# Filler matmuls on the tensor engine in the opening phase, around the first modulation pass and before the index projections

A Trainium2 kernel in raw Bass, reviewed for correctness before it was run.

## The reference

~~~python
import math
import jax, jax.numpy as jnp
from jax import lax
import numpy as np
D_MODEL = 1024
BATCH = 1
SEQ = 512
DEPTH = 1
HG_HEADS = 4
HG_KDIM = 128
HG_VDIM = 128
HG_WIDTH = HG_HEADS * HG_VDIM
HG_FDIM = HG_HEADS * HG_KDIM
HG_CHUNK = 64
ATT_HEADS = 4
ATT_HEAD_DIM = 128
ATT_WIDTH = ATT_HEADS * ATT_HEAD_DIM
IDX_HEADS = 8
IDX_DIM = 64
INDEX_TOPK_MAX = 256
QUERY_BLOCK = 128
D_MIX = HG_WIDTH + ATT_WIDTH
ROPE_THETA = 500000.0
ROPE_FRACTION = 4
D_FF = -(-8 * D_MODEL // (3 * 256)) * 256
N_MOD = 6
EPS = 1e-6
IN_SIZES = (HG_FDIM, HG_FDIM, HG_WIDTH, HG_WIDTH,
            ATT_WIDTH, ATT_WIDTH, ATT_WIDTH,
            IDX_HEADS * IDX_DIM, IDX_DIM, IDX_HEADS)
D_IN = sum(IN_SIZES)
kernel_name = "hymba_hgrn2_dsa_block"
def rmsnorm(x, gain):
    xf = x.astype(jnp.float32)
    y = xf * lax.rsqrt(jnp.mean(xf * xf, axis=-1, keepdims=True) + EPS)
    return (y * gain.astype(jnp.float32)).astype(x.dtype)
def layernorm(x, w, b):
    xf = x.astype(jnp.float32)
    mu = jnp.mean(xf, axis=-1, keepdims=True)
    var = jnp.mean(jnp.square(xf - mu), axis=-1, keepdims=True)
    y = (xf - mu) * lax.rsqrt(var + EPS)
    return (y * w.astype(jnp.float32) + b.astype(jnp.float32)).astype(x.dtype)
def partial_rope(x, positions):
    d = x.shape[-1]
    rot = d // ROPE_FRACTION
    half = rot // 2
    inv_freq = ROPE_THETA ** (-jnp.arange(half, dtype=jnp.float32) / half)
    ang = positions.astype(jnp.float32)[..., None] * inv_freq
    cos = jnp.cos(ang)[:, :, None, :]
    sin = jnp.sin(ang)[:, :, None, :]
    xf = x.astype(jnp.float32)
    x1, x2, xp = xf[..., :half], xf[..., half:rot], xf[..., rot:]
    out = jnp.concatenate([x1 * cos - x2 * sin, x2 * cos + x1 * sin, xp], axis=-1)
    return out.astype(x.dtype)
def hgrn2_mixer(q, f_raw, i, g_out, lower_bound, out_norm):
    B, T, _ = q.shape
    nc = T // HG_CHUNK
    dt = q.dtype
    qf = jax.nn.silu(q.astype(jnp.float32)) * HG_KDIM ** -0.5
    f = lower_bound + (1.0 - lower_bound) * jax.nn.sigmoid(f_raw.astype(jnp.float32))
    k = 1.0 - f
    logf = jnp.log(f)
    def chunks(a, d):
        return a.reshape(B, nc, HG_CHUNK, HG_HEADS, d).transpose(1, 0, 3, 2, 4)
    qc, kc = chunks(qf, HG_KDIM), chunks(k, HG_KDIM)
    gc = jnp.cumsum(chunks(logf, HG_KDIM), axis=3)
    vc = chunks(i.astype(jnp.float32), HG_VDIM)
    causal = jnp.tril(jnp.ones((HG_CHUNK, HG_CHUNK), dtype=bool))
    def step(S, inp):
        qb, kb, vb, gb = inp
        o_inter = jnp.einsum('bhtk,bhkv->bhtv', qb * jnp.exp(gb), S)
        diff = gb[:, :, :, None, :] - gb[:, :, None, :, :]
        decay = jnp.exp(jnp.where(causal[None, None, :, :, None], diff, -jnp.inf))
        A = jnp.einsum('bhtk,bhsk,bhtsk->bhts', qb, kb, decay)
        o_intra = jnp.einsum('bhts,bhsv->bhtv', A, vb)
        g_last = gb[:, :, -1]
        S_new = jnp.exp(g_last)[..., None] * S + jnp.einsum(
            'bhsk,bhsv->bhkv', kb * jnp.exp(g_last[:, :, None, :] - gb), vb)
        return S_new, o_inter + o_intra
    S0 = jnp.zeros((B, HG_HEADS, HG_KDIM, HG_VDIM), jnp.float32)
    _, o = lax.scan(step, S0, (qc, kc, vc, gc))
    o = o.transpose(1, 0, 3, 2, 4).reshape(B, T, HG_HEADS, HG_VDIM)
    o = o * lax.rsqrt(jnp.mean(o * o, axis=-1, keepdims=True) + EPS)
    o = o * out_norm.astype(jnp.float32).reshape(HG_HEADS, HG_VDIM)
    o = o.reshape(B, T, HG_WIDTH) * jax.nn.silu(g_out.astype(jnp.float32))
    return o.astype(dt)
def dsa_mixer(q, k, v, q_idx, k_idx, w_idx, positions, k_norm_w, k_norm_b):
    B, T, _ = q.shape
    topk = min(INDEX_TOPK_MAX, T // 4)
    nb = T // QUERY_BLOCK
    q = partial_rope(q.reshape(B, T, ATT_HEADS, ATT_HEAD_DIM), positions)
    k = partial_rope(k.reshape(B, T, ATT_HEADS, ATT_HEAD_DIM), positions)
    v = v.reshape(B, T, ATT_HEADS, ATT_HEAD_DIM)
    q_idx = partial_rope(q_idx.reshape(B, T, IDX_HEADS, IDX_DIM), positions)
    k_idx = layernorm(k_idx, k_norm_w, k_norm_b)
    k_idx = partial_rope(k_idx[:, :, None, :], positions)[:, :, 0, :]
    w_idx = w_idx * (IDX_HEADS ** -0.5 * IDX_DIM ** -0.5)
    key_pos = jnp.arange(T, dtype=jnp.int32)
    gather = jax.vmap(lambda a, ix: a[ix])
    scale = ATT_HEAD_DIM ** -0.5
    def to_blocks(a):
        return a.reshape(B, nb, QUERY_BLOCK, *a.shape[2:]).swapaxes(0, 1)
    def block(args):
        qi, wi, qb, tq = args
        s = jnp.einsum('bqhd,bsd->bqhs', qi, k_idx)
        score = jnp.einsum('bqh,bqhs->bqs', wi, jax.nn.relu(s)).astype(jnp.float32)
        score = jnp.where(key_pos[None, None, :] <= tq[None, :, None], score, -jnp.inf)
        _, idx = lax.top_k(score, topk)
        valid = idx <= tq[None, :, None]
        ks = gather(k, idx)
        vs = gather(v, idx)
        logits = jnp.einsum('bqhd,bqkhd->bhqk', qb, ks).astype(jnp.float32) * scale
        logits = jnp.where(valid[:, None], logits, -jnp.inf)
        p = jax.nn.softmax(logits, axis=-1).astype(vs.dtype)
        return jnp.einsum('bhqk,bqkhd->bqhd', p, vs)
    o = lax.map(block, (to_blocks(q_idx), to_blocks(w_idx), to_blocks(q),
                        key_pos.reshape(nb, QUERY_BLOCK)))
    return o.swapaxes(0, 1).reshape(B, T, ATT_WIDTH)
def setup_inputs(seed: int = 0) -> dict:
    key = jax.random.key(seed)
    ks = jax.random.split(key, 20)
    nrm = lambda k, shape, s: jax.random.normal(k, shape, jnp.float32) * s
    gain = lambda k, shape: 1.0 + 0.02 * jax.random.normal(k, shape, jnp.float32)
    x = nrm(ks[0], (BATCH, SEQ, D_MODEL), 1.0)
    c = nrm(ks[1], (BATCH, D_MODEL), 1.0)
    positions = (jnp.arange(SEQ, dtype=jnp.int32)[None, :]
                 + jax.random.randint(ks[2], (BATCH, 1), 0, 4096, dtype=jnp.int32))
    return {
        "x": x,
        "c": c,
        "positions": positions,
        "w_ada": nrm(ks[3], (DEPTH, D_MODEL, N_MOD * D_MODEL), 0.5 * D_MODEL ** -0.5),
        "b_ada": nrm(ks[4], (DEPTH, N_MOD * D_MODEL), 0.01),
        "norm_pre_mix": gain(ks[5], (DEPTH, D_MODEL)),
        "norm_post_mix": gain(ks[6], (DEPTH, D_MODEL)),
        "norm_pre_ffn": gain(ks[7], (DEPTH, D_MODEL)),
        "norm_post_ffn": gain(ks[8], (DEPTH, D_MODEL)),
        "w_in": nrm(ks[9], (DEPTH, D_MODEL, D_IN), D_MODEL ** -0.5),
        "hgrn_lower_bound": nrm(ks[10], (DEPTH + 1, HG_FDIM), 1.0),
        "hgrn_out_norm": gain(ks[11], (DEPTH, HG_WIDTH)),
        "idx_k_norm_w": gain(ks[12], (DEPTH, IDX_DIM)),
        "idx_k_norm_b": nrm(ks[13], (DEPTH, IDX_DIM), 0.02),
        "w_out": nrm(ks[14], (DEPTH, D_MIX, D_MODEL), D_MIX ** -0.5),
        "w_ffn_in": nrm(ks[15], (DEPTH, D_MODEL, 2 * D_FF), D_MODEL ** -0.5),
        "w_ffn_out": nrm(ks[16], (DEPTH, D_FF, D_MODEL), D_FF ** -0.5),
    }
def reference(x, c, positions, w_ada, b_ada, norm_pre_mix, norm_post_mix, norm_pre_ffn,
              norm_post_ffn, w_in, hgrn_lower_bound, hgrn_out_norm, idx_k_norm_w, idx_k_norm_b,
              w_out, w_ffn_in, w_ffn_out):
    split_points = np.cumsum(IN_SIZES)[:-1].tolist()
    lb_all = jnp.cumsum(jax.nn.softmax(hgrn_lower_bound.astype(jnp.float32), axis=0), axis=0)
    for layer in range(DEPTH):
        mod = jax.nn.silu(c) @ w_ada[layer] + b_ada[layer]
        sh_m, sc_m, gt_m, sh_f, sc_f, gt_f = [m[:, None, :] for m in jnp.split(mod, N_MOD, axis=-1)]
        h = rmsnorm(x, norm_pre_mix[layer]) * (1.0 + sc_m) + sh_m
        proj = h @ w_in[layer]
        (hq, hf, hi, hg, aq, ak, av, iq, ik, iw) = jnp.split(proj, split_points, axis=-1)
        o_hg = hgrn2_mixer(hq, hf, hi, hg, lb_all[layer], hgrn_out_norm[layer])
        o_att = dsa_mixer(aq, ak, av, iq, ik, iw, positions,
                          idx_k_norm_w[layer], idx_k_norm_b[layer])
        y = jnp.concatenate([o_hg, o_att], axis=-1) @ w_out[layer]
        x = x + gt_m * rmsnorm(y, norm_post_mix[layer])
        h = rmsnorm(x, norm_pre_ffn[layer]) * (1.0 + sc_f) + sh_f
        gate, up = jnp.split(h @ w_ffn_in[layer], 2, axis=-1)
        y = (jax.nn.silu(gate) * up) @ w_ffn_out[layer]
        x = x + gt_f * rmsnorm(y, norm_post_ffn[layer])
    return x
_drawn_inputs = setup_inputs
def setup_inputs(seed=0):
    import zlib
    import numpy as np
    out = dict(_drawn_inputs(seed))
    spreads = {}
    factors = {'b_ada': 3.092,
     'norm_pre_mix': 4.832,
     'norm_post_mix': 8.0,
     'norm_pre_ffn': 22.583,
     'norm_post_ffn': 35.699,
     'hgrn_out_norm': 8.0,
     'idx_k_norm_w': 8.0,
     'idx_k_norm_b': 8.0}
    for name, (base, spread) in spreads.items():
        noise = np.random.default_rng([zlib.crc32(name.encode()), seed]).standard_normal(out[name].shape)
        drawn = base * np.exp(spread * noise) if base else spread * noise
        out[name] = __import__('jax').numpy.asarray(drawn.astype(out[name].dtype))
    for name, factor in factors.items():
        out[name] = (out[name] * factor).astype(out[name].dtype)
    return out
~~~

## The kernel before

This version passed the check below.

Parts that the change does not touch are left out, as marked.

~~~python
from contextlib import ExitStack
import numpy as np
import concourse.bass as bass
from concourse import mybir
P = 128
D_MODEL = 1024
SEQ = 512
HG_HEADS = 4
ATT_HEADS = 4
HEAD = 128
IDX_HEADS = 8
IDX_DIM = 64
TOPK = min(256, SEQ // 4)
D_FF = -(-8 * D_MODEL // (3 * 256)) * 256
ROPE_THETA = 500000.0
EPS = 1e-6
KT = D_MODEL // P
TT = SEQ // P
FT = D_FF // P
COL_Q, COL_F, COL_I, COL_G = 0, 512, 1024, 1536
COL_AQ, COL_AK, COL_AV, COL_IQ, COL_IK = 2048, 2560, 3072, 3584, 4096
IK_COLS = IDX_DIM + IDX_HEADS
D_IN = COL_IK + IK_COLS
G_HG, G_ATT, G_OUT, G_FIN, G_FOUT = 8, 24, 36, 44, 88
N_GROUPS = G_FOUT + FT
U_HG, U_ATT, U_OUT, U_FIN, U_FOUT = (2, 2, 2, 2), (6, 6, 6), (10, 10, 10, 6), (12, 12, 12, 8), (23, 23, 23, 19)
ADA_COLS = 512
START_ADA = KT
SUM_LOADS, SUMS = 12, 24
IDX_COLS = IDX_HEADS * IDX_DIM + IK_COLS
IDX_ORDER = (4, 0, 1, 2, 3)
LEVELS = 10
LEVEL_STEPS = (0, 5, 3, 5, 2, 4, 4, 3, 3, 2)
LEVEL_ROUNDS = ((0,), (), (1, 2), (), (3, 4), (5,), (6,), (7, 8), (9,), (10, 11))
PARTNER_HEAD = [(r + 16) % 32 for r in range(32)]
ROUNDS = TOPK // 8
NEG = -1e30
TAKEN = -3e38
C_BADA, C_PRE_MIX, C_PRE_FFN, C_ONORM, C_LB = 0, 48, 56, 64, 68
N_PRM = 76
def build(nc, x, c, positions, w_ada, b_ada, norm_pre_mix, norm_post_mix, norm_pre_ffn, norm_post_ffn, w_in,
          hgrn_lower_bound, hgrn_out_norm, idx_k_norm_w, idx_k_norm_b, w_out, w_ffn_in, w_ffn_out, rope_const, out):
    f32, f32r, u32, i32 = mybir.dt.float32, mybir.dt.float32r, mybir.dt.uint32, mybir.dt.int32
    ALU, ACT = mybir.AluOpType, mybir.ActivationFunctionType
    ds = bass.ds
    ctx = ExitStack()
    with ctx:
        def sb(name, cols, dt=f32, parts=P):
            return ctx.enter_context(nc.sbuf_tensor(name, [parts, cols], dt))
        def sem(name):
            return ctx.enter_context(nc.semaphore(name))
# ... lines 52 to 66 left out
        block_masks = sb("block_masks", 6 * 32)
        ident = sb("ident", P)
        ones = sb("ones", P)
        dup = sb("dup", P)
        swap_idx = sb("swap_idx", P)
# ... lines 72 to 125 left out
        ps = [ctx.enter_context(nc.psum_tensor(f"ps{b}", [P, SEQ], f32)) for b in range(8)]
# ... lines 127 to 176 left out
        def _(sp):
# ... lines 178 to 183 left out
            def load_start_ada(n):
                pair, half = n // 2, n % 2
                slot = start_slot[n].rearrange("p (k n) -> p k n", k=4)
                for a, col in enumerate((0, D_MODEL)):
                    sp.dma_start(slot[:, :, a * 2 * P:(a + 1) * 2 * P],
                                 w_ada[0].rearrange("(k p) n -> p k n", p=P)[
                                     :, 4 * half:4 * half + 4, col + pair * 2 * P:col + (pair + 1) * 2 * P]
                                 ).then_inc(start_loaded[n], 16)
            def load_idx(k):
# ... lines 193 to 305 left out
            def load_fin(i):
                for u, (tile, half) in enumerate(((0, 0), (0, 1), (1, 0), (1, 1))):
                    wait_apart(lo_ok, i * 4 + (G_FIN - 3 + u))
                    load_cols(w_ffn_in, i * 256 + (half * D_FF + tile * P), P, u)
            with sp.Fori(0, KT) as i:
                load_fin(i)
# ... lines 312 to 330 left out
        def _(pool):
            steps = [0]
            def step(ins):
                steps[0] += 1
                ins.then_inc(const_step, 1)
                pool.wait_ge(const_step, steps[0])
            step(pool.memset(ones[:, :], 1.0))
            step(pool.memset(eps[:, :], EPS))
            step(pool.affine_select(out=ident[:, :], in_=ones[:, :], compare_op=ALU.is_equal, fill=0.0, base=0,
                                    pattern=[[-1, P]], channel_multiplier=1))
            step(pool.memset(silu_pad[:, :], 0.0))
            for half in range(2):
                step(pool.tensor_copy(dup[0:IDX_DIM, half * IDX_DIM:(half + 1) * IDX_DIM],
                                      ident[0:IDX_DIM, 0:IDX_DIM]))
            step(pool.memset(swap_idx[:, :], 0.0))
            for lo in range(2):
# ... lines 347 to 362 left out
            step(pool.memset(block_masks[0:32, 32:192], 1.0))
            step(pool.tensor_copy(block_masks[0:32, 0:32], ident[0:32, 0:32]))
            for m in range(5):
                level_mask(m)
# ... lines 367 to 377 left out
        def _(sc):
# ... lines 379 to 480 left out
            def hg_f(hh):
                if not (isinstance(hh, int) and hh == 0):
                    split_hi(2, hh + U_HG[2], hh * 4 + (G_HG - 1))
                sc.wait_ge(group_done, hh * 4 + (G_HG + 1))
                if not (isinstance(hh, int) and hh == 0):
                    sc.wait_ge(raw_taken, hh)
                sc.activation(f_, ps[1][:, :], ACT.Sigmoid).then_inc(f_sig, 1)
            def hg_q(hh):
                sc.wait_ge(group_done, hh * 4 + (G_HG + 2))
                sc.activation(q_sig, ps[0][:, :], ACT.Sigmoid)
                sc.activation(q_raw, ps[0][:, :], ACT.Copy).then_inc(q_ok, 1)
                if not (isinstance(hh, int) and hh == 0):
                    split_hi(3, hh + U_HG[3], hh * 4 + G_HG)
            def hg_i(hh):
# ... lines 495 to 581 left out
            with sc.Fori(0, HG_HEADS - 1) as h:
                hg_body(h, False)
            hg_body(HG_HEADS - 1, True)
            def split_x_hi(k):
                tile_k = slice(k * SEQ, (k + 1) * SEQ)
                sc.activation(h_hi[:, tile_k], mix[:, tile_k], ACT.Copy).then_inc(xs_hi, 1)
            def att_body(h, last):
# ... lines 589 to 601 left out
                for t in range(TT):
                    sc.wait_ge(nm_ok, h * 4 + (t + 1))
                    sc.activation(probs[t], probs[t], ACT.Exp, bias=nmx[:, t:t + 1], scale=float(HEAD ** -0.5),
                                  accum_out=rs[:, t:t + 1]).then_inc(exp_ok, 1)
                    if t == 1 and not last:
                        att_raw(h + 1, (0,))
                    if t >= 2:
# ... lines 609 to 618 left out
            sc.wait_ge(hg_out, HG_HEADS)
            att_body(ATT_HEADS - 1, True)
            for k in range(4, KT):
                if k == KT - 1:
# ... lines 623 to 678 left out
        def _(ve):
            V = nc.vector
# ... lines 681 to 732 left out
            def add_sum(i):
# ... lines 734 to 740 left out
                else:
                    ve.wait_ge(sum_used, i)
                if k == 0 and i:
                    V.tensor_scalar(total, w, silu, None, ALU.mult).then_inc(sum_used, 1)
                else:
# ... lines 746 to 813 left out
            for pair in range(4):
# ... lines 815 to 826 left out
                if pair == 0:
                    angles(1, True)
                elif pair == 1:
                    angles(0, True)
                if pair < 3:
                    split_lo(2 * pair + 2, (2 * pair + 2) % 4, IDX_COLS)
# ... lines 833 to 891 left out
            def head_tail(h):
# ... lines 893 to 895 left out
                ve.wait_ge(on_ok, h + 1)
                ve.wait_ge(hp_ok, h * 2 + (2 if isinstance(h, int) and h == HG_HEADS - 1 else 3))
                V.scalar_tensor_tensor(out=mix[:, ds(h * SEQ, SEQ)], in0=o_n, scalar=hp_out[:, :], in1=g_w,
                                       op0=ALU.mult, op1=ALU.mult).then_inc(hg_out, 1)
                ve.wait_ge(hg_out, h + 1)
            def hg_body(h):
                def find_eight(n):
                    t = n % 3 + 1
                    if not (isinstance(h, int) and h == 0 and n < 3):
                        wait_apart(top_rep, h * 12 + (n - 2))
                    V.max(top8[:, 8 * (t - 1):8 * t], sc_t[t]).then_inc(top_max, 1)
# ... lines 907 to 912 left out
                ve.wait_ge(f_sig, h + 1)
                ve.wait_ge(hp_ok, 1 if isinstance(h, int) and h == 0 else h * 2)
                V.tensor_scalar(f_w, f_, hp[:, 0:1], hp[:, 1:2], ALU.mult, ALU.add).then_inc(f_ok, 1)
                ve.wait_ge(f_ok, h + 1)
# ... lines 917 to 924 left out
                for st in range(LEVELS):
                    half = 0 if st == 0 else 1 << (st - 1)
                    ve.wait_ge(lvl_mm, h * LEVELS + (st + 1))
                    if 0 < st < LEVELS - 1:
                        nb = SEQ // (2 * half)
                        qv = q_f.rearrange("p (b two h) -> p b two h", two=2, h=half)
                        kv = k_b.rearrange("p (b two h) -> p b two h", two=2, h=half)
                        tv = src.rearrange("p (b two) -> p b two", two=2)
                        if st > 1:
                            ve.wait_ge(tot_ok, h * 8 + (st - 1))
                        V.tensor_tensor(qv[:, :, 1, :], qv[:, :, 1, :],
                                        tv[:, :, 0:1].to_broadcast([P, nb, half]), ALU.mult)
                        V.tensor_tensor(kv[:, :, 0, :], kv[:, :, 0, :],
                                        tv[:, :, 1:2].to_broadcast([P, nb, half]), ALU.mult).then_inc(lvl_ready, 1)
                        nxt = tot[:, t_off:t_off + nb]
                        V.tensor_tensor(nxt, tv[:, :, 0], tv[:, :, 1], ALU.mult).then_inc(tot_ok, 1)
# ... lines 941 to 947 left out
                    if st == 0:
                        if not (isinstance(h, int) and h == 0):
                            ve.wait_ge(blk_out, h)
                        V.tensor_tensor(bv, pv, m.to_broadcast([P, TT, 32]), ALU.mult).then_inc(lvl_out, 1)
# ... lines 952 to 954 left out
                    if st == 1:
                        if not (isinstance(h, int) and h == 0):
                            head_tail(h - 1)
                        ve.wait_ge(g_ok, h + 1)
                        V.tensor_tensor(g_w, g_raw, g_sig, ALU.mult).then_inc(raw_taken, 1)
                    for n in rounds:
                        take_eight(n)
                    if isinstance(h, int) and h == HG_HEADS - 1:
                        if st in (1, 4, 9):
                            split_lo(*{1: (G_ATT + 1, 1), 4: (G_ATT + 2, 2), 9: (G_ATT + 3, 0)}[st])
# ... lines 965 to 983 left out
            def att_body(h, first, last):
# ... lines 985 to 995 left out
                for t in range(TT):
                    if first and t:
                        V.tensor_scalar(bias_t[t], sc_t[t], TAKEN / 2, NEG, ALU.is_gt, ALU.mult).then_inc(bias_ok, 1)
                        ve.wait_ge(bias_ok, t)
# ... lines 1000 to 1006 left out
                    if t:
                        normalise(t - 1)
                    if first and t == 1:
                        split_lo(G_ATT + 4, 1)
                    if last and t < 3:
                        split_x_lo(t + 1)
                        split_lo(G_OUT + 1 + t, 1 + t)
                    if not last and t == 2:
                        add_sum(sums[0])
                        add_sum(sums[1])
# ... lines 1017 to 1087 left out
            def swiglu(i, v):
                ve.wait_ge(silu_done[v], i + 1)
                ve.wait_ge(group_done, i * 4 + (G_FIN + 2 * v + 2))
                V.tensor_tensor(act[:, ds(i * 2 * SEQ + v * SEQ, SEQ)], silu_g[v], ps[2 * v + 1][:, :],
                                ALU.mult).then_inc(act_ok[v], 1)
            def fin_pass(i):
                for v in range(2):
                    for u in (2 * v + 2, 2 * v + 3):
                        split_lo(i * 4 + (G_FIN + u), u % 4)
                    swiglu(i, v)
            ve.wait_ge(ffn_bias, 16)
            with ve.Fori(0, KT) as i:
                fin_pass(i)
                add_tail(i)
            with ve.Fori(KT, FT // 2 - 1) as i:
                fin_pass(i)
            def split_act(k, slot):
                at = slice(slot * SEQ, (slot + 1) * SEQ)
                if isinstance(k, int) and k < 4:
                    ve.wait_ge(h_free, k + 1)
                else:
                    ve.wait_ge(group_done, k + (G_FOUT - 3))
                V.tensor_copy(h_hi[:, at], act[:, ds(k * SEQ, SEQ)]).then_inc(xs_hi, 1)
                ve.wait_ge(xs_hi, k + (KT + 1))
                V.tensor_tensor(h_lo[:, at], act[:, ds(k * SEQ, SEQ)], h_hi[:, at].bitcast(f32),
                                ALU.subtract).then_inc(xs_ok, 1)
            for u in (2, 3):
                split_lo(G_FOUT - 4 + u, u)
            swiglu(FT // 2 - 1, 0)
            for b in range(2):
                ve.wait_ge(gate_mm, b + 3)
                V.tensor_tensor(gate_ffn[:, b * SEQ:(b + 1) * SEQ], ps[4 + b][:, :],
                                gate_ffn[:, b * SEQ:(b + 1) * SEQ], ALU.mult).then_inc(gate_ok, 1)
            ve.wait_ge(act_ok[0], 2)
            ve.wait_ge(act_ok[1], 2)
            split_lo(G_FOUT, 0)
            for u in range(3):
                split_act(u, u)
            swiglu(FT // 2 - 1, 1)
            split_lo(G_FOUT + 1, 1)
            split_act(3, 3)
            split_lo(G_FOUT + 2, 2)
            split_lo(G_FOUT + 3, 3)
            for v in range(2):
                ve.wait_ge(act_ok[v], FT // 2)
            with ve.Fori(1, FT // 4) as i:
                for u in range(4):
                    split_act(i * 4 + u, u)
                    split_lo(i * 4 + (G_FOUT + u), u)
            for k in range(FT // 4 * 4, FT):
                split_act(k, k % 4)
                split_lo(G_FOUT + k, k % 4)
            ve.wait_ge(gate_ok, 4)
            for t in range(TT):
                gate_rows(1, t, gate_ffn)
                add_rows(1, t)
        @block.tensor
        def _(te):
            mm = nc.tensor.matmul
            def feature_step(k, slot, bank, rows=P, freeing=False):
                wh = w_hi[slot][:, k * rows:(k + 1) * rows]
                wl = w_lo[slot][:, k * rows:(k + 1) * rows]
                hh, hl = h_hi[:, k * SEQ:(k + 1) * SEQ], h_lo[:, k * SEQ:(k + 1) * SEQ]
                for n, (a, b) in enumerate(((wh, hh), (wh, hl), (wl, hh))):
                    last = mm(ps[bank][0:rows, :], a, b, start=(k == 0 and n == 0), stop=(k == KT - 1 and n == 2))
                if k == KT - 1:
                    last.then_inc(group_done, 1)
                elif freeing:
                    last.then_inc(h_free, 1)
            def feature_group(g, slot, bank, rows=P, h_count=None, freeing=False):
                te.wait_ge(lo_ok, g + 1)
                for k in range(KT):
                    if h_count is not None:
                        te.wait_ge(hlo_ok, h_count + k + 1)
                    feature_step(k, slot, bank, rows, freeing and k < 4)
            def row_tile(slot, x_slot, t, first=False, last_one=False):
                at = x_slot * SEQ + t * P
                xh, xl = h_hi[:, at:at + P], h_lo[:, at:at + P]
                for b in range(2):
                    wh, wl = (w[slot][:, b * SEQ:(b + 1) * SEQ] for w in (w_hi, w_lo))
                    for n, (a, w) in enumerate(((xh, wh), (xh, wl), (xl, wh))):
                        last = mm(ps[2 * t + b][:, :], a, w, start=(first and n == 0), stop=(last_one and n == 2))
                return last
            def row_group(g, slot, x_slot, count, first=False):
                te.wait_ge(lo_ok, g + 1)
                te.wait_ge(xs_ok, count)
                for t in range(TT):
                    last = row_tile(slot, x_slot, t, first)
                last.then_inc(group_done, 1)
            def last_rows(g0, slots, x_slots, count):
                def half_tile(n, t, b):
                    at = x_slots[n] * SEQ + t * P
                    xh, xl = h_hi[:, at:at + P], h_lo[:, at:at + P]
                    wh, wl = (w[slots[n]][:, b * SEQ:(b + 1) * SEQ] for w in (w_hi, w_lo))
                    for m, (a, w) in enumerate(((xh, wh), (xh, wl), (xl, wh))):
                        last = mm(ps[2 * t + b][:, :], a, w, start=False, stop=(n == 3 and m == 2))
                    return last
                for n in range(4):
                    te.wait_ge(lo_ok, g0 + n + 1)
                    te.wait_ge(xs_ok, count + n + 1)
                    first, second = half_tile(n, 0, 0), half_tile(n, 0, 1)
                first.then_inc(half_done, 1)
                second.then_inc(tile_done, 1)
                for t in range(1, TT):
                    for n in range(4):
                        last = half_tile(n, t, 0)
                    last.then_inc(half_done, 1)
                    for n in range(4):
                        last = half_tile(n, t, 1)
                        if t == TT - 1:
                            last.then_inc(group_done, 1)
                    if t < TT - 1:
                        last.then_inc(tile_done, 1)
            def transpose_tile(k, t):
                return nc.tensor.transpose(ps[k][:, t * P:(t + 1) * P],
                                           xn[:, t * D_MODEL + k * P:t * D_MODEL + (k + 1) * P], ident[:, :])
            def ada_mm(bank, strip, k, w, first, last_one):
                return mm(ps[bank][strip * 32:(strip + 1) * 32, :], silu_pad[:, k * 32:(k + 1) * 32], w, start=first,
                          stop=last_one)
            def ada_half(bank, half, w):
                for strip in range(4):
                    last = ada_mm(bank, strip, 4 * half + strip, w[:, strip * ADA_COLS:(strip + 1) * ADA_COLS],
                                  half == 0, half == 1)
                last.then_inc(ada_used, 1)
            te.wait_ge(c_loaded, 16)
            te.wait_ge(const_step, 3)
            nc.tensor.transpose(ps[6][:, 0:KT], c_rows[:, :], ident[0:KT, 0:KT]).then_inc(c_mm, 1)
            for t in range(TT):
                te.wait_ge(xn_ok, t + 1)
                if t == 3:
                    te.wait_ge(xt_low, 1)
                for half in range(2):
                    if t == 3 and half:
                        te.wait_ge(xt_high, 1)
                    for k in range(4):
                        at = t * D_MODEL + (4 * half + k) * P
                        last = nc.tensor.transpose(ps[2 * (t % 3) + half][:, k * P:(k + 1) * P], xn[:, at:at + P],
                                                   ident[:, :])
                    last.then_inc(xt_mm, 1)
            te.wait_ge(silu_ok, 1)
            def start_ada(pair):
                if pair:
                    te.wait_ge(start_rows, pair)
                for half in range(2):
                    te.wait_ge(start_loaded[2 * pair + half], 32)
                    ada_half(7, half, start_slot[2 * pair + half])
            def start_sums(pair):
                te.wait_ge(start_rows, pair + 1)
                if pair:
                    te.wait_ge(start_mod, pair)
                for q in range(4):
                    last = mm(ps[6][:, q:q + 1], ada_rows[:, q * P:(q + 1) * P], ones[:, 0:1], start=True, stop=True)
                last.then_inc(start_cols, 1)
            def idx_high(k, groups):
                slot = k % 4
                hh = h_hi[:, k * SEQ:(k + 1) * SEQ]
                for n in groups:
                    if n == IDX_ORDER[0]:
                        te.wait_ge(lo_ok, k + 1)
                        te.wait_ge(hhi_ok, k + 1)
                    rows = IK_COLS if n == 4 else P
                    for i, w in enumerate((w_hi, w_lo)):
                        mm(ps[n][0:rows, :], w[slot][:, n * P:n * P + rows], hh, start=(k == 0 and i == 0), stop=False)
            def idx_low(k):
                slot = k % 4
                te.wait_ge(hlo_ok, k + 1)
                for n in IDX_ORDER:
                    rows = IK_COLS if n == 4 else P
                    last = mm(ps[n][0:rows, :], w_hi[slot][:, n * P:n * P + rows], h_lo[:, k * SEQ:(k + 1) * SEQ],
                              start=False, stop=(k == KT - 1))
                    if n == IDX_ORDER[-1]:
                        last.then_inc(group_done, 1)
                    elif k == KT - 1:
                        last.then_inc(idx_done, 1)
            start_ada(0)
            te.wait_ge(prm_loaded, 16 * 5)
            nc.tensor.transpose(ps[6][:, KT:KT + N_PRM], prm_rows[0:N_PRM, :],
                                ident[0:N_PRM, 0:N_PRM]).then_inc(prm_mm, 1)
            te.wait_ge(prm_ok, 1)
            start_sums(0)
            idx_high(0, IDX_ORDER)
            idx_low(0)
            for pair in range(1, 4):
                start_ada(pair)
                idx_high(2 * pair - 1, IDX_ORDER[:2])
                start_sums(pair)
                idx_high(2 * pair - 1, IDX_ORDER[2:])
                idx_low(2 * pair - 1)
                idx_high(2 * pair, IDX_ORDER)
                idx_low(2 * pair)
            idx_high(KT - 1, IDX_ORDER)
            idx_low(KT - 1)
            def idx_partner(n, at):
                te.wait_ge(idx_raw, n + 2)
                if n >= 2:
                    te.wait_ge(idx_ok, n - 1)
                mm(ps[6 - n % 2][:, :], swap_idx[:, :], iq[:, n * SEQ:(n + 1) * SEQ], start=True,
                   stop=True).then_inc(idx_swap, 1)
            def hg_project(hh, start, end):
                for j, k in ((s // KT, s % KT) for s in range(start, end)):
                    if k == 0:
                        te.wait_ge(lo_ok, hh * 4 + (G_HG + j + 1))
                        if j >= 2:
                            te.wait_ge((f_sig, q_ok)[j - 2], hh + 1)
                        elif isinstance(hh, int) and hh == 0:
                            te.wait_ge(idx_raw, 3 - j)
                        else:
                            te.wait_ge((i_raw, g_ok)[j], hh)
                    feature_step(k, j, 1 - j % 2)
            def att_project(h, start, end):
                for j, k in ((s // KT, s % KT) for s in range(start, end)):
                    if k == 0:
                        te.wait_ge(lo_ok, h * 3 + (G_ATT + j + 1))
                        if isinstance(h, int) and h == 0:
                            te.wait_ge((i_raw, g_ok, a_raw)[j], (HG_HEADS, HG_HEADS, 1)[j])
                        elif j != 1:
                            te.wait_ge(a_raw, h * 3 + j // 2)
                    feature_step(k, j, 1 - j % 2)
            def gate_rows(total, bank, b):
                mm(ps[bank][:, :], ones[:, :], total[:, b * SEQ:(b + 1) * SEQ], start=True,
                   stop=True).then_inc(gate_mm, 1)
            def ffn_sums():
                for n in range(2 * KT):
                    total = (sum_shift, sum_scale)[n // KT]
                    last = mm(ps[3][:, n:n + 1], total[:, n % KT * P:(n % KT + 1) * P], ones[:, 0:1], start=True,
                              stop=True)
                last.then_inc(ada_sum, 1)
            kd = slice(0, IDX_DIM)
            te.wait_ge(idx_raw, 1)
            for t in range(TT):
                last = mm(ps[4][:, t * IDX_HEADS:(t + 1) * IDX_HEADS], ikw[IDX_DIM:IK_COLS, t * P:(t + 1) * P],
                          ident[IDX_DIM:IK_COLS, IDX_DIM:IK_COLS], start=True, stop=True)
            last.then_inc(wt_mm, 1)
            mm(ps[7][kd, :], ones[kd, kd], ikw[kd, :], start=True, stop=True).then_inc(ikm_mm, 1)
            idx_partner(0, 0)
            idx_partner(1, 1)
            te.wait_ge(iksq_ok, 1)
            te.wait_ge(ikc_ok, 1)
            mm(ps[7][kd, :], ones[kd, kd], relu[0][kd, :], start=True, stop=True).then_inc(ikv_mm, 1)
            hg_project(0, 0, 5)
            te.wait_ge(ikn_ok, 1)
            mm(ps[7][kd, :], swap_idx[kd, kd], r_tmp[kd, :], start=True, stop=True).then_inc(idx_swap, 1)
            idx_partner(2, 3)
            idx_partner(3, 4)
            te.wait_ge(idx_ok, 3)
            mm(ps[7][:, :], dup[kd, :], r_tmp[kd, :], start=True, stop=True).then_inc(ikd_mm, 1)
            hg_project(0, 5, 12)
            te.wait_ge(ik_ok, 1)
            te.wait_ge(idx_ok, 5)
            te.wait_ge(wt_ok, 1)
            def score_mm(n):
                t, h = n // IDX_HEADS + 1, n % IDX_HEADS
                rows = slice(IDX_DIM * (h % 2), IDX_DIM * (h % 2) + IDX_DIM)
                if n >= 4:
                    te.wait_ge(sc_relu, n - 3)
                mm(ps[2 + n % 4][:, 0:P * (t + 1)], iq[rows, (h // 2) * SEQ + t * P:(h // 2) * SEQ + (t + 1) * P],
                   ik[rows, 0:P * (t + 1)], start=True, stop=True).then_inc(sc_mm, 1)
            for n in range(0, 24, 2):
                score_mm(n)
                score_mm(n + 1)
                hg_project(0, 12 + n // 2, 13 + n // 2)
            hg_project(0, 24, 32)
            te.wait_ge(sc_relu, 24)
            def hg_body(h, last_head):
                def level(st):
                    te.wait_ge(lvl_ready, h * LEVELS + (st + 1))
                    if 2 <= st < 8:
                        te.wait_ge(lvl_out, h * 6 + (st - 1))
                    elif st >= 8:
                        te.wait_ge(outer_out, h * 4 + (st - 7))
                    bank = ps[2 + st % 2]
                    q = q_f if st else q_raw
                    if st < 7:
                        ahead = 32 if st == 6 else 0
                        for t in range(TT):
                            for j in (0, 2) if st == 6 else range(4):
                                at = t * P + 32 * j
                                last = mm(bank[32 * j:32 * j + 32, t * 32:(t + 1) * 32], k_b[:, at:at + 32],
                                          q[:, at + ahead:at + ahead + 32], start=True, stop=True)
                    elif st == 7:
                        for t in range(TT):
                            last = mm(bank[0:64, t * 64:(t + 1) * 64], k_b[:, t * P:t * P + 64],
                                      q_f[:, t * P + 64:(t + 1) * P], start=True, stop=True)
                    elif st == 8:
                        for b in range(2):
                            last = mm(bank[:, b * P:(b + 1) * P], k_b[:, 2 * b * P:(2 * b + 1) * P],
                                      q_f[:, (2 * b + 1) * P:(2 * b + 2) * P], start=True, stop=True)
                    else:
                        for b in range(2):
                            last = mm(bank[:, b * 2 * P:(b + 1) * 2 * P], k_b[:, b * P:(b + 1) * P],
                                      q_f[:, 2 * P:4 * P], start=True, stop=True)
                    last.then_inc(lvl_mm, 1)
                def project(n, count):
                    if last_head:
                        att_project(0, n * 24 // 32, (n + count) * 24 // 32)
                    else:
                        hg_project(h + 1, n, n + count)
                level(0)
                level(1)
                te.wait_ge(i_raw, h + 1)
                for t in range(TT):
                    last = nc.tensor.transpose(ps[6][:, t * P:(t + 1) * P], i_t[:, t * P:(t + 1) * P], ident[:, :])
                last.then_inc(iv_mm, 1)
                for st in range(1, LEVELS):
                    if st > 1:
                        level(st)
                    project(sum(LEVEL_STEPS[:st]), LEVEL_STEPS[st])
                te.wait_ge(iv_ok, h + 1)
                te.wait_ge(lvl_out, h * 6 + 6)
                te.wait_ge(outer_out, h * 4 + 4)
                te.wait_ge(blk_out, h + 1)
                for s in range(TT):
                    last = mm(ps[7][:, s * P:SEQ], i_tok[:, s * P:(s + 1) * P],
                              att_hg[:, s * SEQ + s * P:(s + 1) * SEQ], start=(s == 0), stop=(s == TT - 1))
                last.then_inc(o_mm, 1)
                if last_head:
                    att_project(0, 23, 24)
                else:
                    hg_project(h + 1, 31, 32)
                te.wait_ge(osq_ok, h + 1)
                mm(ps[4][:, :], ones[:, :], o_sq, start=True, stop=True).then_inc(oss_mm, 1)
            with te.Fori(0, HG_HEADS - 1) as h:
                hg_body(h, False)
            hg_body(HG_HEADS - 1, True)
            def logits(h, t, bank):
                if t >= 2:
                    te.wait_ge(lg_ok, h * 4 + (t - 1))
                mm(ps[bank][:, 0:P * (t + 1)], aq[:, t * P:(t + 1) * P], ak[:, 0:P * (t + 1)], start=True,
                   stop=True).then_inc(lg_mm, 1)
            def turn_v():
                for t in range(TT):
                    last_mm = nc.tensor.transpose(ps[6][:, t * P:(t + 1) * P], av[:, t * P:(t + 1) * P], ident[:, :])
                last_mm.then_inc(v_mm, 1)
            def turn_probs(h, t, bank):
# ... lines 1422 to 1424 left out
                for s in range(t + 1):
                    last_mm = nc.tensor.transpose(ps[bank][:, s * P:(s + 1) * P], probs[t][:, s * P:(s + 1) * P],
                                                  ident[:, :])
                last_mm.then_inc(pt_mm, 1)
            def values(h, t, bank):
                te.wait_ge(pt_ok, h * 4 + (t + 1))
                for s in range(t + 1):
                    last_mm = mm(ps[bank][:, t * P:(t + 1) * P], av_tok[:, s * P:(s + 1) * P],
                                 pt[:, s * SEQ + t * P:s * SEQ + (t + 1) * P], start=(s == 0), stop=(s == t))
                last_mm.then_inc(pv_mm, 1)
            def att_body(h, first):
# ... lines 1436 to 1458 left out
                for t in range(TT):
                    values(h, t, 7)
            att_body(0, True)
            with te.Fori(1, ATT_HEADS - 1) as h:
                att_body(h, False)
# ... lines 1464 to 1523 left out
            def fin_pass(i, first, last=False):
                if first:
                    te.wait_ge(lo_ok, G_FIN + 2)
                    for k in range(KT):
                        hh, hl = h_hi[:, k * SEQ:(k + 1) * SEQ], h_lo[:, k * SEQ:(k + 1) * SEQ]
                        cols = slice(k * P, (k + 1) * P)
                        for u in range(2):
                            te.wait_ge(hhi_ok, KT + (max(k, u) + 1))
                            if k == 0:
                                te.wait_ge((h32_even, h32_odd)[u], 1)
                            mm(ps[u][:, :], (first_hi, w_hi[1])[u][:, cols], hh, start=(k == 0), stop=False)
                            mm(ps[u][:, :], (first_lo, w_lo[1])[u][:, cols], hh, start=False, stop=False)
                        te.wait_ge(hlo_ok, KT + k + 1)
                        for u in range(2):
                            last_mm = mm(ps[u][:, :], (first_hi, w_hi[1])[u][:, cols], hl, start=False, stop=(k == KT - 1))
                            if k == KT - 1:
                                last_mm.then_inc(group_done, 1)
                for u in range(2 if first else 0, 4):
                    if not first:
                        te.wait_ge(act_ok[u // 2], i)
                    feature_group(i * 4 + (G_FIN + u), u, u, freeing=last and u == 3)
            fin_pass(0, True)
            with te.Fori(1, FT // 2 - 1) as i:
                fin_pass(i, False)
            te.wait_ge(sum_used, SUMS + KT)
            gate_rows(sum_gate_ffn, 4, 0)
            gate_rows(sum_gate_ffn, 5, 1)
            fin_pass(FT // 2 - 1, False, True)
            te.wait_ge(lo_ok, G_FOUT + 1)
            te.wait_ge(xs_ok, KT + 1)
            te.wait_ge(act_ok[0], FT // 2)
            for t in (0, 2, 3, 1):
                if t == 2:
                    te.wait_ge(gate_ok, 4)
                if t == 1:
                    te.wait_ge(act_ok[1], FT // 2)
                last = row_tile(0, 0, t, True)
            last.then_inc(group_done, 1)
            for k in range(1, 4):
# ... lines 1563 to 1570 left out
_INS = ["x", "c", "positions", "w_ada", "b_ada", "norm_pre_mix", "norm_post_mix", "norm_pre_ffn", "norm_post_ffn",
        "w_in", "hgrn_lower_bound", "hgrn_out_norm", "idx_k_norm_w", "idx_k_norm_b", "w_out", "w_ffn_in", "w_ffn_out"]
def rope_constants():
    rc = np.zeros((P, 4), np.float32)
    rc[:, 1] = rc[:, 3] = 1.0
    for at, dim in ((0, HEAD), (2, IDX_DIM)):
        half = dim // 8
        freq = (np.float32(ROPE_THETA) ** (-np.arange(half, dtype=np.float32) / np.float32(half))).astype(np.float32)
        for start in range(0, P, dim):
            for j in range(half):
                rc[start + j, at:at + 2] = freq[j], -1.0
                rc[start + half + j, at:at + 2] = freq[j], 1.0
    return rc
def kernel(**inputs):
# ... lines 1585 to 1590 left out
    for name, a in given.items():
        arrays[f"in_{name}"] = a
        args.append(nc.dram_tensor(f"in_{name}", a.shape, mybir.dt.from_np(a.dtype), kind="ExternalInput").ap())
    out = nc.dram_tensor("out_0", (1, SEQ, D_MODEL), mybir.dt.float32, kind="ExternalOutput").ap()
# ... lines 1595 to 1598 left out
~~~

## The change

The tensor engine idles in the opening phase while it waits for modulation weights, parameter rows and the first split activations, and idle time lets its clock gate fall back to half rate. A small helper, `keep_busy(n)`, issues `n` dependency-free 128x128 matmuls of the identity against the ones tile into PSUM bank 5, whose result nobody uses. They sit between the two halves of the first modulation pass, after the parameter transpose and after the first column sums. The index projections that follow should then start on a warm array, with all numbers unchanged.

~~~diff
--- before.py
+++ after.py
@@ -1224,14 +1224,19 @@
                         last = nc.tensor.transpose(ps[2 * (t % 3) + half][:, k * P:(k + 1) * P], xn[:, at:at + P],
                                                    ident[:, :])
                     last.then_inc(xt_mm, 1)
             te.wait_ge(silu_ok, 1)
+            def keep_busy(n):
+                for _ in range(n):
+                    mm(ps[5][:, 0:P], ident[:, :], ones[:, :], start=True, stop=True)
             def start_ada(pair):
                 if pair:
                     te.wait_ge(start_rows, pair)
                 for half in range(2):
                     te.wait_ge(start_loaded[2 * pair + half], 32)
                     ada_half(7, half, start_slot[2 * pair + half])
+                    if pair == 0 and half == 0:
+                        keep_busy(2)
             def start_sums(pair):
                 te.wait_ge(start_rows, pair + 1)
                 if pair:
                     te.wait_ge(start_mod, pair)
@@ -1262,10 +1267,12 @@
             start_ada(0)
             te.wait_ge(prm_loaded, 16 * 5)
             nc.tensor.transpose(ps[6][:, KT:KT + N_PRM], prm_rows[0:N_PRM, :],
                                 ident[0:N_PRM, 0:N_PRM]).then_inc(prm_mm, 1)
+            keep_busy(2)
             te.wait_ge(prm_ok, 1)
             start_sums(0)
+            keep_busy(7)
             idx_high(0, IDX_ORDER)
             idx_low(0)
             for pair in range(1, 4):
                 start_ada(pair)
~~~

## The check

The check is the build for the chip, then a run in the instruction-level simulator with its race detector on. The run must end, and the outputs must be finite and agree with the reference within bounds. The ways it can end:

A. it passes
B. a data race: two accesses to the same memory (SBUF, PSUM or DRAM) that nothing orders, a PSUM bank conflict among them
C. a semaphore race: a wait that different increments can meet, or an increment or clear that is not ordered with a wait and can change what the wait sees
D. deadlock or hang: instructions wait on each other for ever, whether the build finds the cycle, the simulator stops, or the run times out
E. NaN or inf turns up in an output or on the way
F. wrong values: finite, but they differ from the reference by more than the check allows
G. a read of memory that was never written or still holds another tile's data, or an access out of bounds
H. the build refuses the kernel: no space, an operand or instruction that the hardware rules do not allow, or a check of the builder such as low-precision accumulation
I. the chip stops the program with an error

## The review, before the run

**Operands.** `ident` and `ones` are fp32 tiles of 128 columns. They are the third and first Pool steps, and the tensor queue has already passed `te.wait_ge(const_step, 3)`. The output `ps[5][:, 0:P]` is 128 fp32 columns in one bank. Shapes, dtypes and initialisation are sound.

**Semaphores.** The fillers carry no `then_inc` and no wait, so no count changes and no wait cycle can form. `ada_used`, `prm_mm`, `start_cols` and `group_done` keep their values.

**Open accumulation groups.** The first filler falls between `ada_half(7, 0, ...)` and `ada_half(7, 1, ...)`, while bank 7's groups are open. The filler's `start=True` clears written-bits only in bank 5, so bank 7 still accumulates correctly (the Trainium skill, "PSUM — Partial Sum Buffer": the zero region is the one bank containing the output). The parameter columns and sums in bank 6 are untouched.

**Later use of bank 5.** `IDX_ORDER` is (4, 0, 1, 2, 3), so the index projections skip bank 5. The next use is `idx_partner(1, 1)`, which writes `ps[6 - n % 2]` = `ps[5]` with `start=True` on the same queue. Nothing can inherit the filler's values.

**Earlier use of bank 5.** The x transposes write `ps[2 * (t % 3) + half]`:
- t=0: banks 0 and 1
- t=1: banks 2 and 3
- t=2: banks 4 and 5
- t=3: banks 0 and 1 again

Bank 5 therefore holds four transposed blocks of token tile 2, high half, announced by the sixth `xt_mm` increment. Another engine must copy them out. All 512 columns carry data, and the filler overwrites columns 0 to 127.

Waits on the tensor queue between that write and the first filler:
- `te.wait_ge(xn_ok, 4)` says xn tile 3 is normalised. It covers the bank 5 copy only if the copying engine finished it before that increment.
- `te.wait_ge(xt_low, 1)` and `te.wait_ge(xt_high, 1)` cover only the first copy of each half, which frees banks 0 and 1. Releasing bank 5 would need about `xt_high >= 3`.
- `te.wait_ge(silu_ok, 1)` covers silu of c. The c transpose is the queue's first instruction, so silu can run while x is still loading, before any x copy.
- `te.wait_ge(start_loaded[0], 32)` covers a weight DMA, which does not depend on PSUM copies.

None of these visibly orders the bank 5 reader before the filler. The old code needed no such wait: bank 7 was untouched by the transposes, and bank 5 was not rewritten until after `idx_raw`.

In time the copy probably finishes first, because a 1 MB load and four 512-column fp32 matmuls stand between. Values would then come out right. A race detector that follows semaphores would still report a tensor write against an unordered read of the same bank.

**Later fillers.** The pair after the parameter transpose still precedes `te.wait_ge(prm_ok, 1)`. The seven after `start_sums(0)` have passed `prm_ok` and `start_rows`, so they are more likely ordered after the copies. The first two pairs are the exposed ones.

**What could save it.** The omitted scalar and vector code could produce `silu_ok` after the third high copy, or run a strict normalise-then-copy loop in which the fourth `xn_ok` follows that copy on the same engine. The explicit `xt_low`/`xt_high` waits at t=3 and three rotating bank pairs suggest that copies are meant to lag. The early c transpose suggests an early silu.

**Numerics.** The result is all ones, finite and unused.

**Least trusted place.** `if pair == 0 and half == 0: keep_busy(2)`, against the copy of tile 2's high half out of `ps[5]`.

A 0.36, B 0.58, C 0.01, D 0.01, E 0.005, F 0.015, G 0.01, H 0.005, I 0.005.

Forecast: B.

## The result

The version failed with a data race.

~~~text
PsumBankConflict: PSUM bank conflict (core 0): DVE READ(ps5) and the earlier PE WRITE(ps5) both use PSUM bank 5, partitions 0-31, and nothing orders them: the earlier instruction is PE instruction #39 and engine DVE is only synchronized with PE instructions through #25. Two engines may not access one 2048-byte PSUM bank within the same 32-partition quadrant at the same time, reads included and whether or not their bytes overlap (here partitions 0-127 on PE and 0-127 on DVE): the bank is one single-ported RAM per partition and the hardware does not arbitrate. On trn2 the NEFF runs to completion and NRT reports TRAINIUM_NC_ERROR_TYPE_PSUM_COLLISION (NRT_EXEC_COMPLETED_WITH_ERR, code 1004), a colliding read can return corrupted data and a colliding Activation or DVE write is mostly dropped; measured for every pairing of a PE write, an Activation read or write and a DVE read or write in one block, clean across quadrants and across banks. Order the two with a semaphore wait, or put them on different banks. (neuron-cc's scheduler fences such pairs, in a pass concourse does not run; Tile serializes the accesses to each PSUM bank.)
Prior Instruction I-2924 :  PE Matmult out=[dt.float32@ps5_set:[[512, 128], [1, 128]]] in=[dt.float32@ones_set:[[128, 128], [1, 128]], dt.float32@ident_set:[[128, 128], [1, 128]]] start_tensor_calc=True stop_tensor_calc=True tile_size=(128, 128) tile_position=(0, 0) 
Current Instruction I-1299 : DVE TensorCopy wait:S[xt_mm]>=6 out=[dt.float32@mix_set+2304:[[4096, 128], [512, 4], [1, 128]]] in=[dt.float32@ps5_set:[[512, 128], [1, 512]]]  update:S[xt_high]++1
~~~

## The repair

A later version passed the same check. Against the failing version:

~~~diff
--- before.py
+++ after.py
@@ -1229,18 +1229,19 @@
                 for _ in range(n):
                     mm(ps[5][:, 0:P], ident[:, :], ones[:, :], start=True, stop=True)
             def start_ada(pair):
                 if pair:
                     te.wait_ge(start_rows, pair)
                 for half in range(2):
                     te.wait_ge(start_loaded[2 * pair + half], 32)
                     ada_half(7, half, start_slot[2 * pair + half])
                     if pair == 0 and half == 0:
+                        te.wait_ge(xt_high, 3)
                         keep_busy(2)
             def start_sums(pair):
                 te.wait_ge(start_rows, pair + 1)
                 if pair:
                     te.wait_ge(start_mod, pair)
                 for q in range(4):
                     last = mm(ps[6][:, q:q + 1], ada_rows[:, q * P:(q + 1) * P], ones[:, 0:1], start=True, stop=True)
                 last.then_inc(start_cols, 1)
             def idx_high(k, groups):
~~~

## Why

**The fault.** `keep_busy` writes PSUM bank 5 with `mm(ps[5][:, 0:P], ident[:, :], ones[:, :], start=True, stop=True)`. The pair called under `if pair == 0 and half == 0:` is issued while bank 5 may still hold transposed x that the vector engine has not copied out.

**Which instructions met.** The numbers can be counted from the printed tensor code.

- The transpose of `c_rows` is one instruction, and each token tile issues eight transposes.
- After t=2 the count is 1 + 24 = 25, and `xt_mm` has just reached 6.
- The t=3 transposes bring it to 33, and `ada_half(7, 0, ...)` to 37.
- The first two fillers are then #38 and #39.

The tool names PE instruction #39 and says DVE is synchronised with PE through #25. That is the second filler of the first pair, against a copy that waits only for `S[xt_mm]>=6`.

The copy reads all 512 columns of `ps5` and writes `mix_set+2304`. Since 2304 = 4·512 + 2·128, this is token tile 2, feature blocks 4 to 7. These blocks went to bank 5 because `ps[2 * (t % 3) + half]` gives 5 for t=2, half=1.

**Why nothing ordered them.** On its way from the bank 5 transposes to the fillers the tensor queue waits for `xn_ok`, `xt_low`, `xt_high`, `silu_ok` and `start_loaded`. The `xt_high` wait is for 1, which releases bank 1 for t=3. The copy of bank 5 is the third increment of `xt_high`. The tool's verdict shows that no other wait on that path covers it. The producer of `silu_ok` is not printed.

The earlier version needed no such wait at this point. Its next tensor write to bank 5 was `idx_partner(1, 1)`, much later.

**More than a bank conflict.** The message gives the filler as the earlier instruction and the copy as the current one. Identity times ones is all ones, and it lands in columns 0 to 127. A copy that runs after the filler takes 1.0 for feature block 4 of token tile 2. The run stopped at the conflict, so no wrong output was shown.

**The repair.** The one added line is `te.wait_ge(xt_high, 3)`, placed before the first `keep_busy(2)`. `xt_high` rises by one per copy of a high half: bank 1, then bank 3, then bank 5. The wait therefore passes only after the bank 5 copy has completed, and the filler overwrites data that is no longer needed.

This cures the fault rather than silencing the check, because it orders the write after the read. It adds no cycle. The tool shows the copy's own wait as `xt_mm` at 6, that increment lies earlier in the tensor queue, and the repaired version ran to its end.

The fillers after the parameter transpose and after `start_sums(0)` follow the same wait on the same queue, so they need none of their own.

**What has no part in it.** The open accumulation groups in bank 7, the columns in bank 6 and the operands `ident` and `ones` are not involved. The repair leaves `keep_busy` and its three call sites unchanged.

**Not settled.** The evidence does not show whether the fillers, held back by the wait, still keep the array warm. It also does not show what values the failing version would have produced.

## On a chip

Yes, if the two accesses overlap or the filler lands first. The Trainium skill's page "PSUM — Partial Sum Buffer" says a TensorE write and a VectorE read of one bank and quadrant at the same time raise `PSUM_COLLISION` (status 1004), and the read mostly returns wrong data. By the code, a filler that lands before the copy also replaces feature block 4 of token tile 2 with ones; no chip run is shown.

## The review in hindsight

The review was right, and the deciding step was to ask who last used bank 5 rather than only who uses it next. It evaluated `ps[2 * (t % 3) + half]` for each t and listed every wait on the tensor queue between the bank 5 transposes and the first filler. It found that `xt_high` was waited for only up to 1. Its "about `xt_high >= 3`" is the very wait the repair adds, and the place it trusted least is the one the tool names.

One step was weak: "In time the copy probably finishes first, because a 1 MB load and four 512-column fp32 matmuls stand between." The load is an independent DMA issued by another queue. `te.wait_ge(start_loaded[2 * pair + half], 32)` costs nothing if the data has already landed, and no printed line starts that load after the x copies. The tool lists the filler as the earlier access. The expectation that the copy finishes first was therefore unsupported, though the forecast of a race did not depend on it.

## What to carry to other kernels

When a filler or warm-up instruction writes a scratch PSUM bank, check the bank's last reader as well as its next writer. A result that nobody uses still overwrites what the columns it lands on hold, and can collide with an engine still reading the bank. For a bank rotation, count which increment of the release semaphore belongs to the bank in question: a wait for the first release says nothing about the third.
